# Two-layer two-stream block with attention, long convolution, Fourier mixing and FFN

A Trainium2 kernel in Tile, and a series of changes to it. Each change is traced through the code, then its result is given.

The kernel runs two layers over an x stream of 512 tokens and a c stream of 256 tokens, with generators that yield modelled time so that `pump` interleaves filler work with the main path. Most matmul operands are split into high and low parts, and `mm3` accumulates three products per tile in PSUM on the tensor engine, while vector, scalar and gpsimd do the norms, convolutions and splits. Weights and tables arrive by DMA into tagged SBUF tiles with a fixed number of slots, such as 27 for "M" and 3 for "L" and "Wm". Modulation vectors come from `mod_block`, which multiplies the padded condition `cpad` by weight tiles into one PSUM bank, and `norm_tile` applies them to transposed, RMS-normalised tokens. The scheduler's tracked dependencies order all reads and writes, and `issue_after` adds issue-order edges between instructions of one engine.

## The inputs

The reference program's inputs, by name, type and shape:

~~~text
x: float32 [1, 512, 1024]
c: float32 [1, 1024]
ctx: float32 [1, 256, 1024]
c_ctx: float32 [1024]
w_mod: float32 [2, 1024, 6144]
b_mod: float32 [2, 6144]
g_pre_mix: float32 [2, 1024]
g_post_mix: float32 [2, 1024]
g_pre_ffn: float32 [2, 1024]
g_post_ffn: float32 [2, 1024]
w_in: float32 [2, 1024, 1792]
g_q: float32 [2, 64]
g_k: float32 [2, 64]
w_fourier: float32 [2, 256, 256]
w_hy_conv: float32 [2, 3, 768]
b_hy_conv: float32 [2, 768]
hy_w1: float32 [2, 33, 64]
hy_b1: float32 [2, 64]
hy_fr1: float32 [2, 64]
hy_w2: float32 [2, 64, 64]
hy_b2: float32 [2, 64]
hy_fr2: float32 [2, 64]
hy_w3: float32 [2, 64, 512]
hy_bias: float32 [2, 256]
w_out: float32 [2, 1024, 1024]
w_up: float32 [2, 1024, 5632]
w_ffn_conv: float32 [2, 3, 5632]
b_ffn_conv: float32 [2, 5632]
w_down: float32 [2, 2816, 1024]
~~~

## The kernel

This version passes the check below. Parts that the changes do not touch are left out, as marked.

~~~python
import math
from contextlib import nullcontext
import concourse.bass as bass
import concourse.tile as tile
from concourse import mybir
from concourse.masks import make_identity
F32 = mybir.dt.float32
F32R = mybir.dt.float32r
I32 = mybir.dt.int32
AF = mybir.ActivationFunctionType
ALU = mybir.AluOpType
AX = mybir.AxisListType
PSUM = bass.MemoryType.PSUM
DRAM = bass.MemoryType.DRAM
P = 128
D = 1024
KD = 8
L = 512
C = 256
HD = 64
NH = 8
NKV = 2
DFF = 2816
MF = DFF // P
EPS = 1e-6
TWO_PI = 2.0 * math.pi
ROUND = 12582912.0
CW1 = 6.28125
CW2 = float(TWO_PI - CW1)
PI_LO = 3.1415925
V_BMOD, V_GPM, V_GPF, V_FCW, V_FCB, V_HCW, V_HCB, V_HB = 0, 48, 56, 64, 196, 240, 258, 264
V_N = 266
class Stream:
    def __init__(self, name, T, idx):
        self.name, self.T, self.NT, self.idx = name, T, T // P, idx
def f32(ap):
    return ap.bitcast(F32)
def tok(ap):
    return ap.rearrange("p (a t) -> p a t", t=256)
C512, C256, CTR, CF512 = 0.216, 0.109, 0.109, 0.86
BUFS = {"M": 27, "T": 5, "Q": 3, "L": 3, "Wr": 2, "Wh": 4, "Wl": 4, "Wm": 3}
RT = True
Z = {'go_mod00': 1.0, 'go_norm_c': 0.3, 'go_hyp_c': 0.5, 'go_kvf_c': 0.5, 'go_q_c': 0.5, 'go_out_c': 1.0, 'go_ffn_c': 0.1, 'go_ffn': [0.1, 0.1], 'SH0': [0.7, 0.7, 0.7, 0.4, 0.5], 'SH1': [0.7, 0.7, 0.7, 0.5, 0.5], 'w_norm_x': 0.0, 'w_attn_c': 0.0, 'w_four_c': 2.0, 'w_norm_cf': 12.0, 'w_gate00': 0.0, 'w_mod_f0': 0.0, 'w_mod10': 8.0, 'w_gate10': 0.0, 'w_mod_f1': 0.0, 'w_taps': 0.0, 'mlat1': 1.0, 'mlat0': 1.2, 'mlat2': 2.0, 'lat': 7.0, 'nt': 0.8, 'nt7': 0.8, 'mg': 2.0, 'hy0': 1.0, 'hy1': 7.0, 'hy2': 14.0, 'tp0': 9.0, 'tp1': 2.5, 'tp2': 1.5, 'tp3': 2.0, 'at0': 1.5, 'at1': 2.0, 'as': 3.5, 'lead': 1, 'wx1': 9.0, 'QK0': [3.0, 7.0, 3.0, 6.0], 'QK1': [5.0, 7.0, 3.0, 6.0], 'TC': [50.0, 10.0, 10.0], 'BG': [0.15, 0.3], 'WN': [9.0, 7.0], 'ND': [3, 4], 'GF': ['Wm', 2.0, 0.0], 'MD': [4, 4, 4, 4], 'DG': [15, 15, 0], 'RC': 3, 'TW': 0.5, 'KE': 4, 'MT': 3, 'PO': [['k', 'f', 'v'], ['f', 'k', 'v']], 'EF': 1, 'E0': 4, 'lane_k': 4, 'el_na': 2, 'el_nx1': 4, 'ec': 3, 'CT': ['T', 'Q', 'T'], 'FX': 1, 'OC': 'qhHkayf'}
NF = 2, 4
OR = "", "hcyqkf"
NC = None, 4
CE = True
CR = "LL"
class Net:
    def __init__(self, tc, I, out, pools):
        self.tc, self.nc, self.I, self.out = tc, tc.nc, I, out
        self.sb, self.psw, self.psn, self.dr = pools
        self.n = 0
        self.now = 0.0
        self.fillers = []
        self.diag, self.root = {}, {}
        self.kp = self.xl = None
        self.X = Stream("x", L, 0)
        self.Cx = Stream("c", C, 1)
    def phase(self, s, g=None):
        pass
    def add(self, name, gen, lane="mod", wait=0.0):
        self.fillers.append([gen, self.now + wait, name, lane])
    def step(self, f):
        self.phase(f[2], f[0])
        try:
# ... lines 67 to 72 left out
    def ready(self, skip=None):
        lanes = {skip}
        for f in self.fillers:
            if f[3] not in lanes and f[1] <= self.now:
                return f
            lanes.add(f[3])
    def pump(self, g, skip=None):
        end = self.now + g
        while self.now < end:
            f = self.ready(skip)
            if f is None:
                heads = {}
                for f in self.fillers:
                    heads.setdefault(f[3], f[1])
                nxt = [v for k, v in heads.items() if k != skip]
                if not nxt or min(nxt) >= end:
                    self.now = end
                    return
# ... lines 91 to 93 left out
    def after(self, name, gen):
        while any(f[2] == name for f in self.fillers):
            yield 0.0, 1.0
        yield from gen
    def need(self, name):
        lane = [f[3] for f in self.fillers if f[2] == name]
        while any(f[2] == name for f in self.fillers):
            f = next(f for f in self.fillers if f[3] == lane[0])
            self.pump(f[1] - self.now, lane[0])
            self.step(f)
# ... lines 104 to 121 left out
    def nm(self, s):
        self.n += 1
        return f"{s}{self.n}"
    def tl(self, shape, dt, tag, s=None):
        return self.sb.tile(shape, dt, tag=tag, name=self.nm(s or tag), bufs=BUFS.get(tag, 1))
    def M(self, s, dt=F32R):
        return self.tl([P, 1024], dt, "M", s)
    def T(self, cols, s="t", dt=F32, parts=P, tag="T"):
        return self.tl([P, 512], dt, tag, s)[:parts, :cols]
    def Ld(self, cols, s, parts=P):
        return self.tl([P, 1024], F32, "L", s)[:parts, :cols]
    def small(self, s, cols, bufs=4, tag=None):
        return self.sb.tile([P, cols], F32, tag=tag or s, bufs=bufs, name=self.nm(s))
    def pw(self):
        return self.psw.tile([P, 1024], F32, tag="w", name=self.nm("pw"))
    def pn(self):
        return self.psn.tile([P, 512], F32, tag="n", name=self.nm("pn"))
    def split(self, hi, lo, src, el=None):
        nc = self.nc
        r = nc.scalar.copy(hi, src)
        (el or nc.vector).tensor_tensor(lo, src, f32(hi), op=ALU.subtract)
        return r
    def load_w(self, src, shape=None, el=None, tag=None, raw=None):
        shape = shape or [P, 1024]
        r = self.tl(shape, F32, raw or tag or "Wr")
        for i, a in enumerate(src if isinstance(src, list) else [src]):
            self.nc.sync.dma_start(r[:, 2 * i : 2 * i + 2] if isinstance(src, list) else r, a)
        h, lo = self.tl(shape, F32R, tag or "Wh"), self.tl(shape, F32R, tag or "Wl")
        self.split(h, lo, r, el)
        return h, lo
    def mm3(self, ps, l, r, first, last, **kw):
        nc = self.nc
        nc.tensor.matmul(ps, l[0], r[0], start=first, stop=False, **kw)
        nc.tensor.matmul(ps, l[0], r[1], start=False, stop=False, **kw)
        nc.tensor.matmul(ps, l[1], r[0], start=False, stop=last, **kw)
    def rsqrt(self, v, n, v2=0.0):
        nc = self.nc
        c = v.shape[1]
        b = 2 if c == 1 else 1
        x, h, y, t = (self.small(f"rs_{e}", c, 2 * b if e == "y" else b, tag=f"rs_{e}{c}") for e in "xhyt")
        nc.vector.tensor_scalar(x, v, v2, n * EPS, op0=ALU.add, op1=ALU.add)
        magic = 0x5F3759DF + ((n.bit_length() // 2) << 23)
        nc.vector.tensor_scalar(y.bitcast(I32), x.bitcast(I32), -0.5, float(magic), op0=ALU.mult, op1=ALU.add)
        nc.vector.tensor_scalar(h, x, -0.5 / n, None, op0=ALU.mult)
        for _ in range(3):
            if c == 1:
                nc.vector.scalar_tensor_tensor(t, y, y, h, op0=ALU.mult, op1=ALU.mult)
            else:
                nc.vector.tensor_tensor(t, y, y, op=ALU.mult)
                nc.vector.tensor_tensor(t, t, h, op=ALU.mult)
            nc.vector.scalar_tensor_tensor(y, t, 1.5, y, op0=ALU.add, op1=ALU.mult)
        return y
    def rstd(self, ss):
        nc = self.nc
        x, h, y, t = (self.small(f"rd_{e}", 1, 8 if e == "y" else 4) for e in "xhyt")
        nc.vector.tensor_scalar(x, ss[:, 0:1], 1.0 / D, EPS, op0=ALU.mult, op1=ALU.add)
        nc.scalar.activation(y, ss[:, 1:2], AF.Sqrt, scale=1.0 / D, bias=x)
# ... lines 179 to 182 left out
        nc.vector.scalar_tensor_tensor(y, t, 1.5, y, op0=ALU.add, op1=ALU.mult)
        return y
    def sumsq_half(self, s, src, h):
        self.nc.scalar.activation(self.T(512, "junk"), src, AF.Square, accum_out=s[:, h : h + 1])
    def row_rstd(self, src):
        s = self.small("ss", 2, 6)
        for h in range(2):
            self.sumsq_half(s, src[:, h * 512 : (h + 1) * 512], h)
        return self.rsqrt(s[:, 0:1], D, s[:, 1:2])
    def rows_rstd(self, xs):
        n = len(xs)
        s = self.small("ssn", 2 * n, 1).rearrange("p (h t) -> p h t", h=2)
        for t, x in enumerate(xs):
            for h in range(2):
                self.nc.scalar.activation(self.T(512, "junk"), x[:, h * 512 : (h + 1) * 512], AF.Square, accum_out=s[:, h, t : t + 1])
        self.nc.vector.tensor_tensor(s[:, 0], s[:, 0], s[:, 1], op=ALU.add)
        return self.rsqrt(s[:, 0], D)
    def const(self, n, shape):
        return self.sb.tile(shape, F32, tag=n, bufs=1, name=n)
    def conds(self):
        nc, t = self.nc, self.const
        cv = t("cv", [P, KD, 2])
        nc.sync.dma_start(cv, self.I["cvec"])
        self.cpad = t("cpad", [P, KD, 32])
        nc.vector.memset(self.cpad, 0.0)
        nc.scalar.activation(self.cpad[:, :, 0:2], cv, AF.Silu)
    def consts(self):
        nc, I, t = self.nc, self.I, self.const
        self.ident = t("ident", [P, P])
        make_identity(nc, self.ident)
        self.vec = []
        for l in range(2):
            v = t(f"vec{l}", [P, V_N])
            nc.sync.dma_start(v, I["vec"][l])
            self.vec.append(v)
        self.ones = t("ones", [P, 1])
        nc.vector.memset(self.ones, 1.0)
    def more_consts(self):
        nc, I, t = self.nc, self.I, self.const
        self.sel = t("sel", [P, 2])
        nc.sync.dma_start(self.sel, I["sel"])
    def mod_load(self, l, b, q, tag="Wm"):
        w = self.tl([P, 4, 256], F32, tag, "wm")
        with self.tc.issue_after(self.xl) if self.xl else nullcontext():
            self.nc.sync.dma_start(w, self.I["w_mod"][l, b, q])
        return w
    def mod_block(self, l, b, out, ahead=None, tag="Wm"):
        nc = self.nc
        ps = self.pn()
        if not ahead and l == 0:
            for h in range(2):
                w = [self.mod_load(l, b, 2 * h + i, tag) for i in range(2)]
                cs = slice(h * 256, h * 256 + 256)
                for i in (1, 0):
                    for g in range(4):
                        nc.tensor.matmul(ps[32 * g : 32 * g + 32, cs], self.cpad[:, i * 4 + g, :], w[i][:, g, :], start=i == 1, stop=i == 0, skip_group_check=True)
                if h == 0:
                    yield 0.88, 2 * self.mlat
        for q in range(0 if not ahead and l == 0 else 4):
            w = ahead[b, q] if ahead else self.mod_load(l, b, q, tag)
            cs = slice(q // 2 * 256, q // 2 * 256 + 256)
            for g in range(4):
                nc.tensor.matmul(ps[32 * g : 32 * g + 32, cs], self.cpad[:, q % 2 * 4 + g, :], w[:, g, :], start=q % 2 == 0, stop=q % 2 == 1, skip_group_check=True)
            if q < 3:
                yield 0.44, self.mlat
        s = self.small("mods", 512, 1)
        self.mods = nc.scalar.copy(s, ps).ins
        out.append(s)
        yield 0.44, Z["mg"]
    def mod_chan(self, l, which, out, ahead=None):
        nc = self.nc
        vec = self.vec[l]
        A = self.small("modA", 16, 3).rearrange("p (k s) -> p k s", s=2)
        B = self.small("modB", 16, 3).rearrange("p (k s) -> p k s", s=2)
        for dst, off in ((B, 0), (A, 1)):
            blk = which * 6 + off * 2
            for h in range(2):
                o = []
                yield from self.mod_block(l, blk + h, o, ahead)
                pt = self.pn()
                for c in range(4):
                    nc.tensor.transpose(pt[:, c * P : (c + 1) * P], o[0][:, c * P : (c + 1) * P], self.ident)
                view = pt.rearrange("p (c g r) -> p c r g", c=4, g=4)[:, :, 0:2, :]
                nc.vector.tensor_reduce(dst[:, 4 * h : 4 * h + 4, :], view, axis=AX.X, op=ALU.add)
                yield 0.44, 0.0
            bias = vec[:, V_BMOD + which * 24 + off * 8 : V_BMOD + which * 24 + off * 8 + 8]
            nc.vector.tensor_tensor(dst, dst, bias.unsqueeze(2).broadcast_to([P, 8, 2]), op=ALU.add)
        g = vec[:, (V_GPF if which else V_GPM) :][:, 0:8].unsqueeze(2).broadcast_to([P, 8, 2])
        nc.vector.scalar_tensor_tensor(A, A, 1.0, g, op0=ALU.add, op1=ALU.mult)
        out[l, which] = (A, B)
    def mod_gate(self, l, which, streams, tag="Wm"):
        nc, I = self.nc, self.I
        G = [self.M("G", F32) for _ in streams]
        for h in range(2):
# ... lines 277 to 280 left out
            for st, g in zip(streams, G):
                ps = self.pn()
                nc.tensor.matmul(ps, self.sel[:, st.idx : st.idx + 1].broadcast_to([P, P]), o[0], start=True, stop=True)
                gh = g[:, h * 512 : (h + 1) * 512]
                nc.vector.tensor_tensor(gh, ps, bb[:, 0], op=ALU.add)
# ... lines 286 to 297 left out
    def turn(self, ps, n, b):
        nc = self.nc
        x, dg = self.diag.get(id(n), (n, None))
        for k in range(4):
            src = x[:, (4 * b + k) * P : (4 * b + k + 1) * P]
            if dg is None:
                nc.tensor.transpose(ps[:, k * P : (k + 1) * P], src, self.ident)
            else:
                nc.tensor.matmul(ps[:, k * P : (k + 1) * P], src, dg, start=True, stop=True)
        if b:
            self.diag.pop(id(n), None)
    def norm_pre(self, x, n, dve=False, root=False):
        if root:
            s = self.small("ss", 2, 6)
            for h in range(2):
                self.sumsq_half(s, x[:, h * 512 : (h + 1) * 512], h)
            r = self.rstd(s)
        else:
            r = self.row_rstd(x)
        if dve:
            for h in range(2):
                self.nc.vector.tensor_scalar(n[:, h * 512 : (h + 1) * 512], x[:, h * 512 : (h + 1) * 512], r, None, op0=ALU.mult)
        else:
            self.nc.scalar.activation(n, x, AF.Copy, scale=r)
        return n
    def norm_tile(self, st, t, n, AB, el=None, dve=4):
        nc = self.nc
        el = el or nc.gpsimd
        A, B = AB
        kp = 1024 // st.T
        if t == 0:
            st.hh = [[self.M("h").rearrange("p (a k t) -> p a k t", k=kp, t=256) for _ in range(KD // kp)] for _ in range(2)]
            st.h = [tuple(st.hh[e][k // kp][:, :, k % kp, :] for e in range(2)) for k in range(KD)]
        hi, lo = st.hh
        if id(n) in self.root:
            dg = self.small("dg", P, 2)
            nc.vector.tensor_scalar(dg, self.ident, self.root.pop(id(n)), None, op0=ALU.mult)
            self.diag[id(n)] = n, dg
        a, ts = t // 2, slice(t % 2 * P, t % 2 * P + P)
        for b in range(2):
            ps = self.pn()
            self.turn(ps, n, b)
            tf = self.T(512, "tf")
            for k in range(4):
                c = slice(k * P, (k + 1) * P)
                a_, b_ = A[:, 4 * b + k, st.idx : st.idx + 1], B[:, 4 * b + k, st.idx : st.idx + 1]
                if k < dve:
                    nc.vector.tensor_scalar(tf[:, c], ps[:, c], a_, b_, op0=ALU.mult, op1=ALU.add)
                else:
                    nc.scalar.activation(tf[:, c], ps[:, c], AF.Identity, scale=a_, bias=b_)
            for i in range(4 // kp):
                j = 4 * b // kp + i
                self.hi = self.split(hi[j][:, a, :, ts], lo[j][:, a, :, ts], tf[:, i * kp * P : (i + 1) * kp * P].rearrange("p (k t) -> p k t", t=P), el).ins
            yield 4 * CTR, Z["nt"]
    def norm_tile7(self, st, t, n, AB):
        nc = self.nc
        A, B = AB
        if t == 0:
            st.S, st.raw = {}, {}
        def put(name, src, el):
            if name not in st.S:
                st.S[name] = tuple(self.M("h").rearrange("p (k t) -> p k t", t=256) for _ in range(2))
            hi, lo = st.S[name]
            ts = slice(t % 2 * P, t % 2 * P + P)
            self.hi = self.split(hi[:, :, ts], lo[:, :, ts], src.rearrange("p (k t) -> p k t", t=P), el).ins
        dst = [n[:, 0:512], n[:, 512:1024]]
        st.raw[t] = dst
        for b in range(2):
            ps = self.pn()
            self.turn(ps, n, b)
            for k in range(4):
                c = slice(k * P, (k + 1) * P)
                a_, b_ = A[:, 4 * b + k, st.idx : st.idx + 1], B[:, 4 * b + k, st.idx : st.idx + 1]
                if k < Z["MD"][t]:
                    self.mod = nc.vector.tensor_scalar(dst[b][:, c], ps[:, c], a_, b_, op0=ALU.mult, op1=ALU.add).ins
                else:
                    nc.scalar.activation(dst[b][:, c], ps[:, c], AF.Identity, scale=a_, bias=b_)
# ... lines 375 to 381 left out
        s2 = self.T(512, "s")
        nc.vector.tensor_tensor(a, a, dst[0], op=ALU.subtract)
        nc.vector.tensor_tensor(dst[0], dst[0], dst[1], op=ALU.add)
        put("S1", dst[0], nc.gpsimd)
        nc.vector.tensor_tensor(s2, dst[1], a, op=ALU.subtract)
        put("S2", s2, nc.vector)
        nc.vector.tensor_tensor(b, b, s2, op=ALU.subtract)
        put("S3", a, nc.gpsimd)
        put("S4", b, nc.vector)
    def keep_h(self, st):
        for e in range(2):
            for i, t in enumerate(st.hh[e]):
                self.nc.sync.dma_start(self.dr["h"][e, i], f32(t.rearrange("p a k t -> p (a k t)")))
    def fetch_h(self, st):
        st.hh = [[self.M("h") for _ in range(2)] for _ in range(2)]
        for e in range(2):
            for i, t in enumerate(st.hh[e]):
                self.nc.gpsimd.dma_start(t, self.dr["h"][e, i])
        st.h = [tuple(st.hh[e][k // 4].rearrange("p (a k t) -> p a k t", a=1, k=4)[:, :, k % 4, :] for e in range(2)) for k in range(KD)]
    def norm_all(self, st, xt, AB, pre=False):
        if not pre:
            if st is self.X:
                r = self.rows_rstd(xt)
                self.root = {id(x): r[:, t : t + 1] for t, x in enumerate(xt)}
            else:
                for x in xt:
                    self.norm_pre(x, x)
            yield 0.0, self.lat
        for t in range(st.NT):
            yield from self.norm_tile(st, t, xt[t], AB, self.nc.vector if pre else None, Z["el_na"])
    def proj_acc(self, st, name, l, h, tok_ap, ncol=512, early=0, late=None, w=None):
        acc = [self.pw() for _ in range((st.NT + 1) // 2)]
        n = 1024 // ncol
        w = {} if w is None else w
        for ts in ([[0, 1], [2, 3]] if late and tok_ap == self.nat else [[0, 2], [1, 3]] if late else [range(st.NT)]):
            if ts[0]:
                self.need(late)
            for q in range(KD // n):
                if q not in w:
                    src = [self.I[name][l, h, i, :, :, :ncol] for i in range(q * n // 2, (q + 1) * n // 2)]
                    w[q] = self.load_w(src, [P, n, ncol], tag="M" if q < early else None, raw="Wr")
                hi, lo = w[q]
                for t in ts:
                    ps = acc[t // 2][:, (t % 2) * 512 : (t % 2) * 512 + ncol]
                    for kk in range(n):
                        k = n * q + kk
                        lh = tuple(tok_ap(st, a, t) for a in st.h[k])
                        self.mm3(ps, lh, (hi[:, kk], lo[:, kk]), k == 0, k == KD - 1)
                    yield 3 * n * ncol * C512 / 512, 0.0
        self.acc = [acc[t // 2][:, (t % 2) * 512 : (t % 2) * 512 + ncol] for t in range(st.NT)]
    def nat(self, st, a, t):
        return a[:, t // 2, t % 2 * P : t % 2 * P + P]
    def par(self, st, a, t):
        half = st.NT // 2
        par, i = t // half, t % half
        return a[:, i, par:256:2]
    def load_gains(self, l):
        nc, I = self.nc, self.I
        gq = self.tl([P, 4, HD], F32, "gq")
        nc.sync.dma_start(gq, I["gqk"][l].partition_broadcast(P))
        nc.gpsimd.tensor_scalar(gq[:, 0:2], gq[:, 0:2], HD**-0.5, None, op0=ALU.mult)
        self.gq = gq
    def rope_tables(self):
        nc, I = self.nc, self.I
        self.tabs = []
        rc2 = self.tl([P, 2, 2, 4, HD], F32, "L", "rc")
        with self.behind_c():
            nc.gpsimd.dma_start(rc2, I["rope"])
        for e in range(2):
            rc = rc2[:, e]
            tab = self.sb.tile([P, 2, 4, HD], F32, tag="rtab", bufs=2, name=self.nm("rtab"))
            for s in range(2):
                nc.gpsimd.tensor_tensor(tab[:, s], rc[:, s], self.gq[:, 2 * e + s, :].unsqueeze(1).broadcast_to([P, 4, HD]), op=ALU.mult)
            self.tabs.append(tab)
    def head_norm_rope(self, raw, nh, rstd, e, t, rope):
        nc = self.nc
        v = lambda s: self.T(nh * HD, s, tag="Q").rearrange("p (h d) -> p h d", d=HD)
        n = v("qn")
        nc.vector.tensor_tensor(n, raw, rstd.unsqueeze(2).broadcast_to([P, nh, HD]), op=ALU.mult)
        if not rope:
            nc.vector.tensor_tensor(n, n, self.gq[:, 2 * e, :].unsqueeze(1).broadcast_to([P, nh, HD]), op=ALU.mult)
            return n
# ... lines 464 to 474 left out
    def head_sumsq(self, dst, ps, n):
        nc = self.nc
        sq = self.T(n, "sq")
        nc.scalar.activation(sq, ps, AF.Square)
        nc.vector.tensor_reduce(dst, sq.rearrange("p (h d) -> p h d", d=HD), axis=AX.X, op=ALU.add)
    def proj_q(self, l, st, late=None, w=None):
# ... lines 481 to 511 left out
    def alloc_kv(self):
        self.KD_ = [self.M("KDup")[:, :768] for _ in range(NKV)]
        self.KL_ = [self.M("KLo")[:, :768] for _ in range(NKV)]
        for h in range(NKV):
            self.nc.gpsimd.memset(f32(self.KL_[h][64 - 64 * h : 128 - 64 * h]), 0.0)
        self.V_ = [self.M("V")[:, :768].rearrange("p (t c) -> p t c", c=P) for _ in range(NKV)]
# ... lines 518 to 525 left out
        def put_k(t):
            ps = self.acc[t]
            nc.scalar.copy(kraw[:, t], ps[:, 0:P].rearrange("p (h d) -> p h d", d=HD))
            self.head_sumsq(kss[:, t * NKV : (t + 1) * NKV], ps[:, 0:P], P)
        def put_v(t):
            for h in range(NKV):
                v = self.V_[h][:, kt0 + t]
                self.split(v[:, 0:HD], v[:, HD:P], self.acc[t][:, P + h * HD : P + (h + 1) * HD])
        def put_f(t):
            if full:
                fv = st.f[t // 2][:, t % 2]
                self.split(fv[:, 0, :], fv[:, 1, :], self.acc[t][:, 256:512])
# ... lines 538 to 542 left out
    def post_k(self, st, kraw, kss, kt0):
# ... lines 544 to 546 left out
        for t in range(st.NT):
            o = self.head_norm_rope(kraw[:, t], NKV, rstd[:, t * NKV : (t + 1) * NKV], 1, t, st is self.X)
            ks = self.sb.tile([P, NKV, 2, HD], F32R, tag="ks", bufs=2, name=self.nm("ks"))
# ... lines 550 to 561 left out
    def conv3(self, dst, ps, w0, w1, w2, b):
        nc = self.nc
        T = dst.shape[1]
        nc.scalar.activation(dst, ps, AF.Identity, scale=w1, bias=b)
        nc.vector.scalar_tensor_tensor(dst[:, 1:T], ps[:, 0 : T - 1], w0, dst[:, 1:T], op0=ALU.mult, op1=ALU.add)
        nc.vector.scalar_tensor_tensor(dst[:, 0 : T - 1], ps[:, 1:T], w2, dst[:, 0 : T - 1], op0=ALU.mult, op1=ALU.add)
    def proj_hyena(self, l, st, late=None, parts=None, w=None):
# ... lines 569 to 575 left out
        def conv(m, ps):
            cw = [vec[:, V_HCW + 6 * j + m : V_HCW + 6 * j + m + 1] for j in range(3)]
            dst = self.T(st.T, "v") if m >= 4 else (st.x0 + st.u)[m]
            self.conv3(dst, ps, *cw, vec[:, V_HCB + m : V_HCB + m + 1])
            if m >= 4:
                nc.gpsimd.tensor_tensor(st.u[m - 4], st.u[m - 4], dst, op=ALU.mult)
        def weights(m, el=None):
            return self.load_w(self.I["w_in_c"][l, m], [P, KD, P], el)
# ... lines 584 to 597 left out
        if late:
# ... lines 599 to 609 left out
            order = order[2:]
        for i, m in enumerate(order):
            with self.tc.issue_after(self.hi if i else self.mods) if st is self.Cx else nullcontext():
                w = weights(m, nc.gpsimd if st is self.Cx and i < Z["ec"] else None)
            ps = self.pw()[:, : st.T]
            for k in range(KD):
                self.mm3(tok(ps), (w[0][:, k, :], w[1][:, k, :]), st.h[k], k == 0, k == KD - 1)
                if k % 2 and k < KD - 1:
                    yield 6 * C512 * st.T / 512, 0.0
            conv(m, ps)
            yield 6 * C512 * st.T / 512, 0.0
    def sine(self, a, ps, b, fr):
        nc = self.nc
        T = a.shape[1]
        n = self.T(T, "sn", parts=64)
        nc.vector.tensor_scalar(a, ps, b, fr, op0=ALU.add, op1=ALU.mult)
        nc.vector.tensor_scalar(n, a, 1.0 / TWO_PI, ROUND, op0=ALU.mult, op1=ALU.add)
        nc.vector.tensor_scalar(n, n, -ROUND, None, op0=ALU.add)
        for c in (CW1, CW2):
            nc.vector.scalar_tensor_tensor(a, n, -c, a, op0=ALU.mult, op1=ALU.add)
        nc.vector.tensor_scalar(a, a, PI_LO, -PI_LO, op0=ALU.min, op1=ALU.max)
        nc.scalar.activation(a, a, AF.Sin)
        return a
    def dft(self, key, st, a, ft):
        shape = [P, 2, 2, st.NT // 2, P] if key == "hdft" else [P, 2, 2, st.T // 2]
        t = self.tl(shape, F32R, "L", "dft")
        self.nc.gpsimd.dma_start(t, self.I[f"{key}_{st.name}"][a, ft])
        return [(t[:, w, 0], t[:, w, 1]) for w in range(2)]
    def half2(self, s):
        return self.T(512, s).rearrange("p (s d) -> p s d", s=2)
    def behind_c(self):
        return self.tc.issue_after(self.kp) if self.kp else nullcontext()
    def filter_taps(self, l, st, o):
        nc, I = self.nc, self.I
        half = st.NT // 2
        hw = self.sb.tile([64, 644], F32, tag="hw", bufs=1, name=self.nm("hw"))
        zT = self.Ld(st.T, "zT", parts=33)
        with self.behind_c() if st is self.X else nullcontext():
            nc.gpsimd.dma_start(hw, I["hyw"][l])
            nc.gpsimd.dma_start(zT, I["zT_" + st.name])
        w1, w2, w3 = hw[0:33, 4:68], hw[:, 68:132], hw[:, 132:644]
        src, w = zT, w1
        keep = self.M("taps", F32)
        acc = keep[:, 0:512]
        for j in range(2):
            ps = self.pn()
            nc.tensor.matmul(ps[0:64, : st.T], w, src, start=True, stop=True)
            src = self.sine(keep[0:64, 512 : 512 + st.T], ps[0:64, : st.T], hw[:, j : j + 1], hw[:, 2 + j : 3 + j])
            w = w2
            yield CF512 * st.T / 512, Z["tp0"] * st.T / 512
        o["sd"] = sd = []
        for t in range(st.NT):
            par, i = t // half, t % half
            ps = self.pn()
            s0 = i * 256 + par
            nc.tensor.matmul(ps, src[:, s0 : s0 + 255 : 2], w3, start=True, stop=True)
            if t % 2 == 0:
                win2 = self.Ld(1024, "win").rearrange("p (t d) -> p t d", t=2)
                with self.behind_c() if st is self.X else nullcontext():
                    nc.gpsimd.dma_start(win2, I["decay_" + st.name][t // 2])
            win = win2[:, t % 2]
            dec = self.T(512, "dec")
            nc.vector.tensor_tensor(dec, ps, win, op=ALU.mult)
            ab = acc if t == 0 else self.T(512, "fab")
            nc.vector.scalar_tensor_tensor(ab, dec, -1.0, dec, op0=ALU.mult, op1=ALU.max)
            if t:
                nc.gpsimd.tensor_tensor(acc, acc, ab, op=ALU.add)
            f = self.half2("fsd")
            nc.vector.tensor_tensor(f[:, 0, :], dec[:, 0:256], dec[:, 256:512], op=ALU.add)
            nc.gpsimd.tensor_tensor(f[:, 1, :], dec[:, 0:256], dec[:, 256:512], op=ALU.subtract)
            yield 0.0, Z["tp1"]
            q = self.M("sd").rearrange("p (e s d) -> p e s d", e=2, s=2)
            self.split(q[:, 0], q[:, 1], f)
            sd.append(q)
            yield CF512, Z["tp2"]
        yield 0.0, Z["tp3"]
        ps = self.pn()
        for e in range(2):
            nc.tensor.matmul(ps[:, 0:256], self.ones.broadcast_to([P, P]), acc[:, e * 256 : (e + 1) * 256], start=e == 0, stop=e == 1)
        o["inv"] = inv = acc[:, 0:256]
        nc.vector.reciprocal(inv, ps[:, 0:256])
        nc.vector.tensor_scalar(inv, inv, 1.0 / st.T, None, op0=ALU.mult)
        yield CF512, 3.0
    def filter_spectrum(self, l, st, keep, o):
        nc = self.nc
        half = st.NT // 2
        sd, inv = o["sd"], o["inv"]
        for ft in range(half):
            Kt = self.M("K", F32).rearrange("p (s q d) -> p s q d", s=2, q=2)
            for s in range(2):
                mats = self.dft("hdft", st, s, ft)
                ps = self.dft_fwd(st, mats, lambda t: (sd[t][:, 0, s, :], sd[t][:, 1, s, :]))
                eo = self.half2("keo")
                nc.vector.tensor_tensor(eo, ps.rearrange("p (e d) -> p e d", e=2), inv.unsqueeze(1).broadcast_to([P, 2, 256]), op=ALU.mult)
                nc.vector.tensor_tensor(Kt[:, s, 0, :], eo[:, 0], eo[:, 1], op=ALU.add)
                self.kp = nc.gpsimd.tensor_tensor(Kt[:, s, 1, :], eo[:, s], eo[:, 1 - s], op=ALU.subtract).ins
                if ft == 0 and s == 1:
                    pm = self.pn()
                    for r in range(half):
                        for e in range(2):
                            nc.tensor.matmul(pm[0:32, 0:256], mats[0][0][:, r, 0:32], sd[r][:, e, 0, :], start=r == 0 and e == 0, stop=r == half - 1 and e == 1)
                    mid = self.half2("kmid")[0:1]
                    nc.vector.tensor_tensor(mid[:, 0, :], pm[0:1, 0:256], inv[0:1], op=ALU.mult)
                    nc.vector.tensor_copy(mid[:, 1, :], eo[0:1, 1, :])
                    nc.vector.tensor_scalar(Kt[0:1, 0], Kt[0:1, 0], 0.5, None, op0=ALU.mult)
                    nc.vector.tensor_scalar(Kt[0:1, 1], Kt[0:1, 1], 0.0, None, op0=ALU.mult)
                    nc.sync.dma_start(keep["mid"], mid)
                yield half * 6 * C256, 0.0
            nc.sync.dma_start(keep["K"][ft], Kt)
    def dft_fwd(self, st, mats, src):
        half = st.NT // 2
# ... lines 721 to 726 left out
    def hyena(self, l, st, keep):
# ... lines 728 to 734 left out
        for t in range(st.NT):
            s0 = (t % half) * 256 + t // half
            ps = self.pn()
            for m in range(2):
                nc.tensor.transpose(ps[:, m * P : (m + 1) * P], u[m][:, s0 : s0 + 255 : 2], self.ident)
            if t % 2 == 0:
                q2 = self.M("ut").rearrange("p (t e d) -> p t e d", t=2, e=2)
# ... lines 742 to 746 left out
        for ft in range(nf):
# ... lines 748 to 753 left out
            U = v4(self.M("U", F32))
# ... lines 755 to 776 left out
        Y = []
        for ft in range(nf):
# ... lines 779 to 785 left out
            F = U
# ... lines 787 to 867 left out
    def scores(self, st, h, t):
        nc = self.nc
        NK = 768 if st is self.X else 256
        kv = h // (NH // NKV)
        hp = 1024 // st.T
        Q = st.Q[h // hp][:, h % hp]
# ... lines 874 to 889 left out
    def attention(self, st):
        nc = self.nc
        NKT = 6 if st is self.X else 2
        T, NT = st.T, st.NT
        st.p, st.den = {}, {}
        todo = [(h, t) for h in range(NH) for t in range(NT)]
        lead = NT + Z["lead"]
        def ahead(n):
            c = 0.0
            for _ in range(n):
                if todo:
                    c += self.scores(st, *todo.pop(0))
            return c
        yield ahead(2), Z["at0"]
        yield ahead(lead - 2), Z["at1"]
        LAG = 2
# ... lines 906 to 938 left out
    def attention_small(self, st):
        nc = self.nc
        T, NT = st.T, st.NT
# ... lines 942 to 944 left out
        for i in range(NH + 2):
            c = 0.0
            if i < NH:
                kv = i // g
                Q = st.Q[i // hp][:, i % hp]
# ... lines 950 to 995 left out
    def mixf(self, st, k):
        n = 1024 // st.T
        if k // n not in st.mix:
            st.mix[k // n] = self.M("mix", F32).rearrange("p (k t) -> p k t", k=n)
        return st.mix[k // n][:, k % n, :]
    def load_r(self, src):
        x = self.M("xr", F32)
        self.nc.sync.dma_start(x, src)
        return x
    def residual(self, st, t, x, ss):
        nc = self.nc
        y = st.y[t]
        r = self.rstd(ss)
        for h in range(2):
            hs = slice(h * 512, (h + 1) * 512)
            nc.vector.scalar_tensor_tensor(y[:, hs], y[:, hs], r, x[:, hs], op0=ALU.mult, op1=ALU.add)
    def mix_out(self, l, st, src, dst, nxt=None):
        nc = self.nc
        T, NT = st.T, st.NT
# ... lines 1015 to 1026 left out
        G = st.G[0]
        def half(t, ps, h):
            hs = slice(h * 512, (h + 1) * 512)
            self.sumsq_half(ss[t], ps, h)
            nc.vector.tensor_tensor(st.y[t][:, hs], ps, G[:, hs], op=ALU.mult)
# ... lines 1032 to 1051 left out
    def ffn_conv(self, l, m, e, dst, src):
        vec = self.vec[l]
        c = e * MF + m
        cw = [vec[:, V_FCW + 44 * j + c : V_FCW + 44 * j + c + 1] for j in range(3)]
        self.conv3(dst, src, *cw, vec[:, V_FCB + c : V_FCB + c + 1])
# ... lines 1057 to 1095 left out
    def ffn_c(self, l):
        nc, st = self.nc, self.Cx
        G = 2
# ... lines 1099 to 1124 left out
    def ffn_x(self, l):
        nc, st = self.nc, self.X
        G = 2
        g, S = {}, st.S
        EF = nc.gpsimd if Z["EF"] else nc.vector
        w, u = {}, {}
        te = nc.gpsimd
        V_, P_ = nc.vector, nc.gpsimd
        E0, E1 = ([V_, P_][Z["E0"] // 8 % 2], [V_, P_][Z["E0"] // 4 % 2]), ([V_, P_][Z["E0"] // 2 % 2], [V_, P_][Z["E0"] % 2])
        PIN = 1
        def half(a, i):
            return a[:, i * 512 : (i + 1) * 512]
        def quad(a, i):
            return a[:, i * 512 : (i + 1) * 512].rearrange("p (k c) -> p k c", c=P)
        def prep_first(m):
            r = self.tl([P, 1024], F32, "Wm", "r")
            nc.sync.dma_start(r, self.I["w_up"][l, m, 0].rearrange("p k c -> p (k c)"))
            h = self.M("wf"), self.M("wf")
            self.split(*h, r, EF)
            w[m] = {"11": tuple(quad(a, 0) for a in h), "21": tuple(quad(a, 1) for a in h)}
# ... lines 1145 to 1168 left out
        def first(m):
            C = self.T(512, "C", tag=Z["CT"][m > 0])
# ... lines 1171 to 1176 left out
            u[m] = a, C
        def prod(m, ps, left, right, start=True):
            for k in range(4):
                wh, wl = w[m][right]
                sh, sl = S[left]
                self.mm3(ps, (wh[:, k], wl[:, k]), (sh[:, k], sl[:, k]), start and k == 0, k == 3, skip_group_check=True)
            yield 12 * C256, 0.0
        def rest(m):
            a, C0 = u.pop(m)
            C1 = self.T(512, "C", tag=Z["CT"][2])
            C = C0, C1
# ... lines 1188 to 1212 left out
        for i, ms in enumerate(groups):
            for j, m in enumerate(ms):
                if m == 0:
# ... lines 1216 to 1223 left out
                    for n in range(2):
                        u.pop(("w", n))()
                    if l == 0 and Z["RC"] == -1:
                        yield from self.rest_c
                    yield from rest(0)
                    if l == 0 and Z["RC"] == 0:
                        yield from self.rest_c
                    continue
                if m >= NF[l]:
                    yield from first(m)
                if l == 0 and Z["RC"] == m + 0.5:
                    yield from self.rest_c
                yield from rest(m)
                if l == 0 and Z["RC"] == m:
                    yield from self.rest_c
                if i and j == 0:
                    yield from self.ffn_down(l, st, g, groups[i - 1], i == 1)
        self.need("gate_f")
        if l == 0:
            self.need("mod10")
            self.mlat = Z["mlat2"]
            self.add("gate10", self.mod_gate(1, 0, [st]), "mod", Z["w_gate10"])
            self.add("mod_f", self.mod_chan(1, 1, self.AB), "mod", Z["w_mod_f1"])
            self.load_gains(1)
            self.alloc_kv()
            self.need("tail_c1")
            self.fetch_h(self.Cx)
        for c, w_ in self.ffn_down(l, st, g, groups[-1], False, None, 2, self.proj_kvf(1, self.Cx, False, Z["KE"]) if l == 0 else None):
            yield c, Z["TW"] if l == 0 else 0.0
    def load_x(self, src, st):
        r = []
        for t in range(st.NT):
            x = self.M("x", F32)
            i = self.nc.sync.dma_start(x, src[t]).ins
            r.append(x)
        if st is self.X:
            self.xl = i
        return r
    def run(self):
        nc, I = self.nc, self.I
        X, Cx = self.X, self.Cx
        self.lat = Z["lat"]
        self.mlat = Z["mlat0"]
        self.conds()
        self.src = src = {"x": I["x"], "c": I["ctx"]}
        self.AB = AB = {}
        keep = self.dr["keep"]
        X.G, Cx.G = {}, {}
        ahead = {(0, q): self.mod_load(0, 0, q, "M") for q in range(4)}
        xc = self.load_x(src["c"], Cx)
        self.consts()
        ahead.update({(b, q): self.mod_load(0, b, q, "M") for b in (1, 2, 3) for q in range(4)})
        self.more_consts()
        self.load_gains(0)
        taps = {}
        def filters(n, l, st, after=""):
            taps[n] = {}
            self.add("taps_" + n, self.after(after, self.filter_taps(l, st, taps[n])), "taps", Z["w_taps"])
            self.add("filter_" + n, self.after("taps_" + n, self.filter_spectrum(l, st, keep[n], taps[n])), "spec")
        filters("c", 0, Cx)
        for x in xc:
            self.norm_pre(x, x)
        self.go("mod00", self.mod_chan(0, 0, AB, ahead), Z["go_mod00"])
        self.mlat = Z["mlat1"]
        for l in range(2):
            last = l == 1
            self.lay = l
            act = [X] if last else [X, Cx]
            Cx.mix, X.mix = {}, {}
            if not last:
                xt = self.load_x(src["x"], X)
                self.go("norm_c", self.norm_all(Cx, xc, AB[0, 0], True), Z["go_norm_c"])
                self.add("norm_x", self.norm_all(X, xt, AB[l, 0]), "norm", Z["w_norm_x"])
# ... lines 1297 to 1300 left out
                def start_x():
                    self.need("norm_x")
                    if not done:
                        self.rope_tables()
                    if Z["FX"] == 1 and not done:
                        filters("x0", 0, X)
                        filters("x1", 1, X)
# ... lines 1308 to 1377 left out
            def nxt_f(t, xr, l=l, last=last):
                n = self.norm_diag(X.y[t], xr) if Z["DG"][l] >> t & 1 else self.norm_pre(X.y[t], xr, t >= Z["ND"][l], RT)
                gen = self.norm_tile7(X, t, n, AB[l, 1])
                self.add(f"norm_xf{t}", gen, "norm", Z["WN"][l])
# ... lines 1382 to 1417 left out
def hybrid(tc, I, out):
    with (
        tc.tile_pool(name="sb", bufs=1) as sb,
        tc.tile_pool(name="psw", bufs=2, space=PSUM) as psw,
        tc.tile_pool(name="psn", bufs=4, space=PSUM) as psn,
        tc.tile_pool(name="dr", bufs=1, space=DRAM) as drp,
    ):
        d = lambda n, shape: drp.tile(shape, F32, name=n)
# ... lines 1426 to 1429 left out
def _hilo(a):
    import numpy as np
    a = np.asarray(a, np.float64)
    f = a.astype(np.float32)
    hi = ((f.view(np.uint32) + np.uint32(0x800)) & np.uint32(0xFFFFF000)).view(np.float32)
    lo = (a - hi.astype(np.float64)).astype(np.float32)
    lo = ((lo.view(np.uint32) + np.uint32(0x800)) & np.uint32(0xFFFFF000)).view(np.float32)
    return hi, lo
def _shape_constants():
    import numpy as np
    c = {}
    for name, T in (("x", L), ("c", C)):
        H = T // 2
        R = H // P
# ... lines 1444 to 1451 left out
        def tiles(m):
            h, l = _hilo(m)
            return np.stack([a.reshape(R, P, -1).transpose(1, 0, 2) for a in (h, l)], 1)
# ... lines 1455 to 1479 left out
    col = np.tile(np.arange(64, dtype=f), L // 64)
# ... lines 1481 to 1532 left out
def kernel(**inputs):
# ... lines 1534 to 1537 left out
    I = {n: nc.dram_tensor(n, v.shape, mybir.dt.from_np(v.dtype), kind="ExternalInput").ap() for n, v in arrays.items()}
    out = nc.dram_tensor("out_0", (L // P, P, D), F32, kind="ExternalOutput").ap()
# ... lines 1540 to 1544 left out
~~~

## The check

Each version is built for the chip and then run in the instruction-level simulator with its race detector on. The run must end, and the outputs must be finite and agree with the reference within bounds. A version can fail by a data race (a PSUM bank conflict among them), a semaphore race, a deadlock, NaN or inf, wrong values, a read of memory that it has not written, or a refusal by the build. The simulator fills memory that was never written with NaN and refuses most reads of bytes that still belong to an earlier tile. Tile gives a tile its slot at its first write; tiles of one tag take their slots in the order in which the code first writes them, while other ready work may be reordered; a deadlock over slots is found when the kernel is built.

## Change 1, to the kernel above

~~~diff
--- before.py
+++ after.py
@@ -229,16 +229,7 @@
     def mod_block(self, l, b, out, ahead=None, tag="Wm"):
         nc = self.nc
         ps = self.pn()
-        if not ahead and l == 0:
-            for h in range(2):
-                w = [self.mod_load(l, b, 2 * h + i, tag) for i in range(2)]
-                cs = slice(h * 256, h * 256 + 256)
-                for i in (1, 0):
-                    for g in range(4):
-                        nc.tensor.matmul(ps[32 * g : 32 * g + 32, cs], self.cpad[:, i * 4 + g, :], w[i][:, g, :], start=i == 1, stop=i == 0, skip_group_check=True)
-                if h == 0:
-                    yield 0.88, 2 * self.mlat
-        for q in range(0 if not ahead and l == 0 else 4):
+        for q in range(4):
             w = ahead[b, q] if ahead else self.mod_load(l, b, q, tag)
             cs = slice(q // 2 * 256, q // 2 * 256 + 256)
             for g in range(4):
@@ -665,8 +656,7 @@
             nc.tensor.matmul(ps, src[:, s0 : s0 + 255 : 2], w3, start=True, stop=True)
             if t % 2 == 0:
                 win2 = self.Ld(1024, "win").rearrange("p (t d) -> p t d", t=2)
-                with self.behind_c() if st is self.X else nullcontext():
-                    nc.gpsimd.dma_start(win2, I["decay_" + st.name][t // 2])
+                nc.gpsimd.dma_start(win2, I["decay_" + st.name][t // 2])
             win = win2[:, t % 2]
             dec = self.T(512, "dec")
             nc.vector.tensor_tensor(dec, ps, win, op=ALU.mult)
~~~

The change drops the paired-load branch of `mod_block`, so every call takes the four-step loop over `q`, and issues the `win2` load in `filter_taps` without `behind_c`. Two things are to be checked: whether the `win2` load, no longer held behind `self.kp`, gets its "L" slot without a circular wait, and whether each pair of matmuls into `ps` starts and accumulates correctly in ascending `q`.

For X, `st.NT` is 4, so `filter_taps` writes three "L" tiles in this order: `zT`, then `win2` at `t` = 0 and at `t` = 2. The tag has 3 slots served in code order, and the `hw` and `zT` loads still stand under `behind_c`, so `win2` never goes ahead of `zT`. `zT` feeds only the first matmul, since `src` then lies in `keep`. Each `win2` ends at its second `nc.vector.tensor_tensor(dec, ps, win, op=ALU.mult)`, which needs no later "L" tile. The dropped edge takes a wait away and adds none. In `mod_block` each loaded tile is read by its four matmuls before the next yield, so no "Wm" tile is held across one; `ps` is held across yields, as before, and its copy needs no later "n" tile.

In `mod_block`, `q` = 0, 1 write columns 0:256 and `q` = 2, 3 write 256:512; `g` selects a 32-partition quadrant. `start` is true at 0 and 2. The Trainium skill, "PSUM — Partial Sum Buffer", says that this clears written bits of the bank in that quadrant, not data. The clear at 2 meets a finished first half, and 1 and 3 add. `q % 2 * 4 + g` covers all eight blocks per half before `nc.scalar.copy(s, ps)`.

Verdict: it passes the check.

Result: the version passed the check.

## Change 2, on top of change 1

~~~diff
--- before.py
+++ after.py
@@ -26,7 +26,8 @@
 TWO_PI = 2.0 * math.pi
 ROUND = 12582912.0
 CW1 = 6.28125
-CW2 = float(TWO_PI - CW1)
+CW2 = 0.0019350051879882812
+CW3 = float(TWO_PI - CW1 - CW2)
 PI_LO = 3.1415925
 V_BMOD, V_GPM, V_GPF, V_FCW, V_FCB, V_HCW, V_HCB, V_HB = 0, 48, 56, 64, 196, 240, 258, 264
 V_N = 266
@@ -53,8 +54,7 @@
         self.n = 0
         self.now = 0.0
         self.fillers = []
-        self.diag, self.root = {}, {}
-        self.kp = self.xl = None
+        self.diag = {}
         self.X = Stream("x", L, 0)
         self.Cx = Stream("c", C, 1)
     def phase(self, s, g=None):
@@ -189,14 +189,6 @@
         for h in range(2):
             self.sumsq_half(s, src[:, h * 512 : (h + 1) * 512], h)
         return self.rsqrt(s[:, 0:1], D, s[:, 1:2])
-    def rows_rstd(self, xs):
-        n = len(xs)
-        s = self.small("ssn", 2 * n, 1).rearrange("p (h t) -> p h t", h=2)
-        for t, x in enumerate(xs):
-            for h in range(2):
-                self.nc.scalar.activation(self.T(512, "junk"), x[:, h * 512 : (h + 1) * 512], AF.Square, accum_out=s[:, h, t : t + 1])
-        self.nc.vector.tensor_tensor(s[:, 0], s[:, 0], s[:, 1], op=ALU.add)
-        return self.rsqrt(s[:, 0], D)
     def const(self, n, shape):
         return self.sb.tile(shape, F32, tag=n, bufs=1, name=n)
     def conds(self):
@@ -223,8 +215,7 @@
         nc.sync.dma_start(self.sel, I["sel"])
     def mod_load(self, l, b, q, tag="Wm"):
         w = self.tl([P, 4, 256], F32, tag, "wm")
-        with self.tc.issue_after(self.xl) if self.xl else nullcontext():
-            self.nc.sync.dma_start(w, self.I["w_mod"][l, b, q])
+        self.nc.sync.dma_start(w, self.I["w_mod"][l, b, q])
         return w
     def mod_block(self, l, b, out, ahead=None, tag="Wm"):
         nc = self.nc
@@ -320,10 +311,6 @@
             st.hh = [[self.M("h").rearrange("p (a k t) -> p a k t", k=kp, t=256) for _ in range(KD // kp)] for _ in range(2)]
             st.h = [tuple(st.hh[e][k // kp][:, :, k % kp, :] for e in range(2)) for k in range(KD)]
         hi, lo = st.hh
-        if id(n) in self.root:
-            dg = self.small("dg", P, 2)
-            nc.vector.tensor_scalar(dg, self.ident, self.root.pop(id(n)), None, op0=ALU.mult)
-            self.diag[id(n)] = n, dg
         a, ts = t // 2, slice(t % 2 * P, t % 2 * P + P)
         for b in range(2):
             ps = self.pn()
@@ -391,15 +378,11 @@
         st.h = [tuple(st.hh[e][k // 4].rearrange("p (a k t) -> p a k t", a=1, k=4)[:, :, k % 4, :] for e in range(2)) for k in range(KD)]
     def norm_all(self, st, xt, AB, pre=False):
         if not pre:
-            if st is self.X:
-                r = self.rows_rstd(xt)
-                self.root = {id(x): r[:, t : t + 1] for t, x in enumerate(xt)}
-            else:
-                for x in xt:
-                    self.norm_pre(x, x)
+            for x in xt:
+                self.norm_pre(x, x)
             yield 0.0, self.lat
         for t in range(st.NT):
-            yield from self.norm_tile(st, t, xt[t], AB, self.nc.vector if pre else None, Z["el_na"])
+            yield from self.norm_tile(st, t, xt[t], AB, self.nc.vector if pre else None, 4 if pre else Z["el_na"])
     def proj_acc(self, st, name, l, h, tok_ap, ncol=512, early=0, late=None, w=None):
         acc = [self.pw() for _ in range((st.NT + 1) // 2)]
         n = 1024 // ncol
@@ -436,8 +419,7 @@
         nc, I = self.nc, self.I
         self.tabs = []
         rc2 = self.tl([P, 2, 2, 4, HD], F32, "L", "rc")
-        with self.behind_c():
-            nc.gpsimd.dma_start(rc2, I["rope"])
+        nc.gpsimd.dma_start(rc2, I["rope"])
         for e in range(2):
             rc = rc2[:, e]
             tab = self.sb.tile([P, 2, 4, HD], F32, tag="rtab", bufs=2, name=self.nm("rtab"))
@@ -616,7 +598,7 @@
         nc.vector.tensor_scalar(a, ps, b, fr, op0=ALU.add, op1=ALU.mult)
         nc.vector.tensor_scalar(n, a, 1.0 / TWO_PI, ROUND, op0=ALU.mult, op1=ALU.add)
         nc.vector.tensor_scalar(n, n, -ROUND, None, op0=ALU.add)
-        for c in (CW1, CW2):
+        for c in (CW1, CW2, CW3):
             nc.vector.scalar_tensor_tensor(a, n, -c, a, op0=ALU.mult, op1=ALU.add)
         nc.vector.tensor_scalar(a, a, PI_LO, -PI_LO, op0=ALU.min, op1=ALU.max)
         nc.scalar.activation(a, a, AF.Sin)
@@ -628,17 +610,14 @@
         return [(t[:, w, 0], t[:, w, 1]) for w in range(2)]
     def half2(self, s):
         return self.T(512, s).rearrange("p (s d) -> p s d", s=2)
-    def behind_c(self):
-        return self.tc.issue_after(self.kp) if self.kp else nullcontext()
     def filter_taps(self, l, st, o):
         nc, I = self.nc, self.I
         half = st.NT // 2
         hw = self.sb.tile([64, 644], F32, tag="hw", bufs=1, name=self.nm("hw"))
+        nc.gpsimd.dma_start(hw, I["hyw"][l])
+        w1, w2, w3 = hw[0:33, 4:68], hw[:, 68:132], hw[:, 132:644]
         zT = self.Ld(st.T, "zT", parts=33)
-        with self.behind_c() if st is self.X else nullcontext():
-            nc.gpsimd.dma_start(hw, I["hyw"][l])
-            nc.gpsimd.dma_start(zT, I["zT_" + st.name])
-        w1, w2, w3 = hw[0:33, 4:68], hw[:, 68:132], hw[:, 132:644]
+        nc.gpsimd.dma_start(zT, I["zT_" + st.name])
         src, w = zT, w1
         keep = self.M("taps", F32)
         acc = keep[:, 0:512]
@@ -692,7 +671,7 @@
                 eo = self.half2("keo")
                 nc.vector.tensor_tensor(eo, ps.rearrange("p (e d) -> p e d", e=2), inv.unsqueeze(1).broadcast_to([P, 2, 256]), op=ALU.mult)
                 nc.vector.tensor_tensor(Kt[:, s, 0, :], eo[:, 0], eo[:, 1], op=ALU.add)
-                self.kp = nc.gpsimd.tensor_tensor(Kt[:, s, 1, :], eo[:, s], eo[:, 1 - s], op=ALU.subtract).ins
+                nc.gpsimd.tensor_tensor(Kt[:, s, 1, :], eo[:, s], eo[:, 1 - s], op=ALU.subtract)
                 if ft == 0 and s == 1:
                     pm = self.pn()
                     for r in range(half):
@@ -1244,10 +1223,8 @@
         r = []
         for t in range(st.NT):
             x = self.M("x", F32)
-            i = self.nc.sync.dma_start(x, src[t]).ins
+            self.nc.sync.dma_start(x, src[t])
             r.append(x)
-        if st is self.X:
-            self.xl = i
         return r
     def run(self):
         nc, I = self.nc, self.I
~~~

The change normalises the X tiles in place with `norm_pre`, removes the `self.root`, `self.xl` and `self.kp` mechanisms with their issue ordering, and adds `CW3` to `sine`. Two things are to be checked: whether `hw`, `zT`, `rc2` and `w_mod` loads get their slots without a circular wait, and whether every later reader of `xt` needs the scaled values that `norm_pre` leaves.

`hw` has its own one-slot tag, and all its readers, `w1`, `w2`, `w3` and the `sine` scalars, stand in the same `filter_taps`. `zT` takes one of 3 "L" slots for one matmul. `rc2` takes one and is read by four `nc.gpsimd.tensor_tensor` calls into two `rtab` tiles, which have 2 slots. `mod_block` reads each "Wm" tile in four matmuls before loading the next. The yields are unchanged and each tag is served in code order, so deleting issue edges only removes waits.

`norm_pre(x, x)` squares both halves, derives `r`, and then writes `nc.scalar.activation(n, x, AF.Copy, scale=r)` in place. `norm_tile` next calls `turn`; no diagonal is recorded for these tiles, so `nc.tensor.transpose` with `self.ident` delivers the scaled rows, and `A` and `B` are applied once. Raw rows are fetched separately by `load_r` into "M" tiles named "xr".

Either branch on `dve` computes `ps` times `a_` plus `b_`. `CW1`, `CW2` and `CW3` add up to `TWO_PI`, so `sine` still subtracts whole periods.

Verdict: it passes the check.

Result: the version passed the check.

## Change 3, on top of change 1

~~~diff
--- before.py
+++ after.py
@@ -320,10 +320,6 @@
             st.hh = [[self.M("h").rearrange("p (a k t) -> p a k t", k=kp, t=256) for _ in range(KD // kp)] for _ in range(2)]
             st.h = [tuple(st.hh[e][k // kp][:, :, k % kp, :] for e in range(2)) for k in range(KD)]
         hi, lo = st.hh
-        if id(n) in self.root:
-            dg = self.small("dg", P, 2)
-            nc.vector.tensor_scalar(dg, self.ident, self.root.pop(id(n)), None, op0=ALU.mult)
-            self.diag[id(n)] = n, dg
         a, ts = t // 2, slice(t % 2 * P, t % 2 * P + P)
         for b in range(2):
             ps = self.pn()
~~~

The change deletes the block in `norm_tile` that pops an entry of `self.root`, builds the scaled diagonal `dg` and records it in `self.diag`. Two things are to be checked: whether the factors from `rows_rstd` still reach the X tiles before `A` and `B` are applied, and whether `turn` finds in `self.diag` the entry, or the absence of one, that each `n` requires.

`norm_all` for X does not call `norm_pre`. It runs `r = self.rows_rstd(xt)` and stores four columns of `r` in `self.root`, keyed by `id(x)`; the X tiles keep the raw values that `load_x` brought in. The deleted lines were where `norm_tile` popped such a column and multiplied it into `self.ident`. After the deletion the factors are computed and stored, and `norm_tile` goes straight to `turn`.

`turn` does `self.diag.get(id(n), (n, None))`. For the c tiles a missing entry is right, because `run` has already called `self.norm_pre(x, x)` on each of `xc`. For the four X tiles the entry is missing too, so `dg` is `None` and `nc.tensor.transpose(ps[:, k * P : (k + 1) * P], src, self.ident)` moves raw rows into `ps`.

`tf` then holds `A` times raw x plus `B`, without the row's reciprocal RMS, and is split into `st.h` for layer 0. `put_v` takes its values from `self.acc` with no further norm, so the missing factor is carried into the attention values. Everything is written and finite, but output 0 is computed from unnormalised tokens.

Verdict: it gives wrong values.

Result: the version gave wrong values.

~~~text
output 0 (1, 512, 1024): relative error 8.341e-02 (under 2e-2 is asked for); farthest at (0, 354, 311): -4.4896240234375 for -1.3574879169464111
~~~
